# A change to a kernel

A Trainium2 kernel in raw Bass. Each change is traced through the code before it is run; then its result is given, and at the end why.

## The inputs

From the reference program:

~~~python
D_MODEL = 1024
BATCH = 1
SEQ = 2048
DEPTH = 1
DEC_BATCH = 8
DEC_SEQ = 1
PAST_LEN = 16384
PAGE_SIZE = 128
MIX_W = D_MODEL
H_A = D_MODEL // 256
DK = 128
DV = 128
W_A = H_A * DV
QKV_DIM = 2 * H_A * DK + H_A * DV
CONV_W = 4
DN_CHUNK = 64
W_B = MIX_W - W_A
H_B = 4
DH_B = W_B // H_B
GM_CHUNK = 128
D_FF = 4 * D_MODEL
OFF_G = QKV_DIM
OFF_A = OFF_G + W_A
OFF_B = OFF_A + H_A
OFF_U = OFF_B + H_A
OFF_V = OFF_U + W_B
PROJ_DIM = OFF_V + W_B
EPS = 1e-6
kernel_name = "hymba_gdn_gmlp_decode_step"
_drawn_inputs = setup_inputs
def setup_inputs(seed: int = 0) -> dict:
    key = jax.random.key(seed)
    ks = jax.random.split(key, 20)
    f32 = jnp.float32
    def nrm(k, shape, scale):
        return jax.random.normal(k, shape, f32) * scale
    dt = jnp.exp(jax.random.uniform(ks[8], (DEPTH, H_A), f32, math.log(1e-3), math.log(1e-1)))
    return {
        'x_prompt': nrm(ks[0], (BATCH, SEQ, D_MODEL), 1.0),
        'x_sample': nrm(ks[1], (DEC_BATCH, DEC_SEQ, D_MODEL), 1.0),
        'state_delta': nrm(ks[2], (DEPTH, DEC_BATCH, H_A, DK, DV), 0.05),
        'state_conv': nrm(ks[3], (DEPTH, DEC_BATCH, CONV_W - 1, QKV_DIM), 1.0),
        'norm_mix_g': 1.0 + nrm(ks[4], (DEPTH, D_MODEL), 0.05),
        'w_in': nrm(ks[5], (DEPTH, D_MODEL, PROJ_DIM), D_MODEL ** -0.5),
        'conv_w': nrm(ks[6], (DEPTH, CONV_W, QKV_DIM), CONV_W ** -0.5),
        'A_log': jnp.log(jax.random.uniform(ks[7], (DEPTH, H_A), f32, 1.0, 16.0)),
        'dt_bias': dt + jnp.log(-jnp.expm1(-dt)),
        'o_norm_g': 1.0 + nrm(ks[9], (DEPTH, DV), 0.05),
        'v_norm_g': 1.0 + nrm(ks[10], (DEPTH, W_B), 0.05),
        'w_s': nrm(ks[11], (DEPTH, H_B, GM_CHUNK, GM_CHUNK), GM_CHUNK ** -0.5),
        'b_s': 1.0 + nrm(ks[12], (DEPTH, H_B, GM_CHUNK), 0.1),
        'w_o': nrm(ks[13], (DEPTH, MIX_W, D_MODEL), MIX_W ** -0.5),
        'norm_ffn_g': 1.0 + nrm(ks[14], (DEPTH, D_MODEL), 0.05),
        'w_up': nrm(ks[15], (DEPTH, D_MODEL, D_FF), D_MODEL ** -0.5),
        'w_down': nrm(ks[16], (DEPTH, D_FF, D_MODEL), D_FF ** -0.5),
        'norm_f_g': 1.0 + nrm(ks[17], (D_MODEL,), 0.05),
    }
def setup_inputs(seed=0):
    import zlib
    import numpy as np
    out = dict(_drawn_inputs(seed))
    spreads = {}
    factors = {'o_norm_g': 3.177}
    for name, (base, spread) in spreads.items():
        noise = np.random.default_rng([zlib.crc32(name.encode()), seed]).standard_normal(out[name].shape)
        drawn = base * np.exp(spread * noise) if base else spread * noise
        out[name] = __import__('jax').numpy.asarray(drawn.astype(out[name].dtype))
    for name, factor in factors.items():
        out[name] = (out[name] * factor).astype(out[name].dtype)
    return out
~~~

## The kernel

This version passes the check below. Parts that the changes do not touch are left out, as marked.

~~~python
from contextlib import ExitStack
import concourse.bass as bass
from concourse import mybir
F32 = mybir.dt.float32
F32R = mybir.dt.float32r
I32 = mybir.dt.int32
ALU = mybir.AluOpType
ACT = mybir.ActivationFunctionType
AX = mybir.AxisListType
P = 128
D = 1024
KT = D // P
T = 2048
NCH = T // P
NS = 8
TW = T + NS
H = 4
DK = 128
HW = H * DK
QKV = 3 * HW
# ... lines 21 to 23 left out
NCONV = QKV // P
# ... lines 25 to 32 left out
def heads(ap, n=H):
    return ap.rearrange("p (h d) -> p h d", h=n)
# ... lines 35 to 38 left out
def wait(eng, sem, value):
    if isinstance(value, int) and value <= 0:
        return
    eng.wait_ge(sem, value)
class Own:
    def __init__(self, sem):
        self.sem, self.n = sem, 0
# ... lines 46 to 51 left out
def rsqrt(eng, sem, base, r, m, tmp, fused=False):
# ... lines 53 to 70 left out
    rsqrt(dve, sem, base, r, m, tmp, fused=True)
# ... lines 72 to 86 left out
    def scales(self, eng, pair, col, n=2, r=P):
# ... lines 88 to 92 left out
    def scaled(self, eng, pair, col, out, src, gain, r=P):
        eng.wait_ge(self.refined, (pair + 1) * RSQRT_STEPS)
        return eng.scalar_tensor_tensor(out=out, in0=src, scalar=self.rs[0:r, col:col + 1], in1=gain[0:r, :],
                                        op0=ALU.mult, op1=ALU.mult)
class Norm(Stats):
    def __init__(self, c, st, tag, gain, junk, xn, hi, lo, bank, two_banks):
        super().__init__(c, st, tag, junk)
        self.gain, self.xn, self.hi, self.lo, self.bank, self.two_banks = gain, xn, hi, lo, bank, two_banks
        self.xn_made, self.turned, self.hi_made, self.lo_made = (c.sem(tag + n) for n in
# ... lines 102 to 104 left out
    def turn(self, pe, m, k, r=P):
        pe.wait_ge(self.xn_made, m + 1)
        for half in range(2):
# ... lines 108 to 112 left out
            last.then_inc(self.turned, 1)
    def cut_hi(self, act, m, k, cols, r=P):
        for half in range(2):
            act.wait_ge(self.turned, m * 2 + half + 1)
            act.activation(self.hi[:, 4 * half:4 * half + 4, cols], heads(self.bank(k, half)[:, 0:4 * r]),
                           ACT.Copy).then_inc(self.hi_made, 1)
    def cut_lo(self, dve, m, k, cols, r=P):
        for half in range(2):
            dve.wait_ge(self.hi_made, m * 2 + half + 1)
            dve.tensor_tensor(self.lo[:, 4 * half:4 * half + 4, cols], heads(self.bank(k, half)[:, 0:4 * r]),
                              self.hi[:, 4 * half:4 * half + 4, cols].bitcast(F32), ALU.subtract).then_inc(self.lo_made, 1)
# ... lines 124 to 150 left out
def softplus_gates(c, st, ab_tok, rows, cols, a_log, dtb, g, beta, tag):
    sb, sem = st.sb, c.sem
# ... lines 153 to 163 left out
    def dve(eng):
        bc = lambda ap: ap.unsqueeze(1).to_broadcast(shape)
# ... lines 166 to 175 left out
        eng.tensor_scalar(g, x[:], -1.0, None, ALU.mult).then_inc(g_made, 1)
    return act, dve, g_made
NB5 = 5
# ... lines 179 to 184 stand in the diff
LAST_KEYS = 17
ROWS = [*range(8), None, *range(8, 16)]
NORM_GROUPS = [[0, 1], [2, 3], [4, 5], [6, 7], [8], [9, 10], [11, 12], [13, 14], [15, 16]]
# ... lines 188 to 193 left out
def steps_at():
    total = sum((HALF - 1 - j) * j for j in range(1, HALF - 1))
    tiles = range(LAST_KEYS + 1, NT)
    out, done, j = {t: [] for t in tiles}, 0, 1
    for n, t in enumerate(tiles):
        while j < HALF - 1 and (done < total * (n + 1) / len(tiles) or t == NT - 1):
            out[t].append(j)
            done += (HALF - 1 - j) * j
# ... lines 202 to 204 left out
def gates(c, io, st, bank, const_made):
    nc, sem = c.nc, c.sem
    al = st.sb("al_b", [P, H])
    dtb = st.sb("dtb_b", [P, H])
    ab_turned, sums, sums_copied, loaded = sem("ab_turned"), sem("sums"), sem("sums_copied"), sem("al_loaded")
# ... lines 210 to 221 left out
    def sp(eng, step):
        if step == 1:
            eng.dma_start(al[:], io["A_log"][0:1, :].to_broadcast([P, H])).then_inc(loaded, 16)
            eng.dma_start(dtb[:], io["dt_bias"][0:1, :].to_broadcast([P, H])).then_inc(loaded, 16)
        else:
            eng.wait_ge(gT_made, 1)
            eng.dma_start(io["g_dram"], gT[:]).then_inc(g_stored, 16)
# ... lines 229 to 242 left out
    def act(eng, step):
        if step == 1:
            eng.wait_ge(loaded, 32)
# ... lines 246 to 253 left out
        else:
            eng.wait_ge(g_turned, 1)
            eng.activation(gT[:], bank[0][0:NCH * H, P:2 * P], ACT.Copy).then_inc(gT_made, 1)
    def dve(eng, step):
        if step == 1:
            eng.wait_ge(loaded, 32)
# ... lines 260 to 270 left out
class Keys:
    def __init__(self, c, io, room, bank, ga_exp):
        self.c, self.io, self.bank, self.ga_exp = c, io, bank, ga_exp
        tile = lambda n: room[:, n * HW:(n + 1) * HW]
        self.kt, self.em, self.nm = [tile(0), tile(1)], [tile(2), tile(3)], [tile(4), tile(5)]
        self.blk = room[:, 0:HALF * HALF].rearrange("p (i j) -> p i j", j=HALF)
        self.part = c.ab_room[:, 0:1024]
        names = """kt_loaded0 kt_loaded1 em_loaded0 em_loaded1 n_stored0 n_stored1 kk_ready dif_made sel_made e_made diag_made ss_made ms_made rsqrt alpha_made negb_made n_made
            blk_loaded tb_made tb_stored negg_made""".split()
# ... lines 280 to 282 left out
        self.nv = io["n_dram"].rearrange("(b h c) (i j) -> b c i h j", b=2, h=H, j=HALF)
        self.pv = io["p_dram"].rearrange("(f p) t -> p f t", p=P)
    def load(self, sp, n):
        s = self.s
        wait(sp, s["kk_ready"], n - 1)
        sp.dma_start(heads(self.kt[n % 2]), self.pv[:, H:2 * H, n * P:(n + 1) * P]).then_inc(s[f"kt_loaded{n % 2}"], 16)
        wait(sp, s["n_made"], n - 1)
        sp.dma_start(self.em[n % 2], self.io["g_dram"][n * H:(n + 1) * H, :].rearrange("(a h) i -> a (h i)", a=1)
                     .to_broadcast([P, HW])).then_inc(s[f"em_loaded{n % 2}"], 16)
    def store(self, sp, n):
        sp.wait_ge(self.s["n_made"], n + 1)
        nm, stored = heads(self.nm[n % 2]), self.s[f"n_stored{n % 2}"]
        for b in range(2):
            at = slice(b * HALF, (b + 1) * HALF)
            sp.dma_start(self.nv[b, n], nm[at, :, at]).then_inc(stored, 16)
        sp.dma_start(self.io["n21_dram"][n].rearrange("i (h j) -> i h j", h=H), nm[HALF:P, :, 0:HALF]).then_inc(stored, 16)
    def load_blocks(self, sp):
# ... lines 300 to 309 stand in the diff
        pool.tensor_tensor(heads(em), heads(em), along(self.c.ga[:, n, 2, :]), ALU.subtract).then_inc(s["dif_made"], 1)
        pool.wait_ge(s["dif_made"], n + 1)
        pool.affine_select(out=heads(em), in_=heads(em), compare_op=ALU.is_ge, fill=NEVER, base=-1,
                           pattern=[[0, H], [-1, P]], channel_multiplier=1).then_inc(s["sel_made"], 1)
# ... lines 314 to 316 left out
    def products(self, pe, n):
        pe.wait_ge(self.s[f"kt_loaded{n % 2}"], 16 * (n // 2 + 1))
        wait(pe, self.s["n_made"], n - 1)
        for h in range(H):
            k = head(self.kt[n % 2], h)
# ... lines 322 to 347 left out
        if n == NCH - 1:
            dve.tensor_tensor(c.negg[:], c.negb[:], c.ga[:, :, 3, :], ALU.mult).then_inc(s["negg_made"], 1)
    def eliminate(self, dve, j):
# ... lines 351 to 356 stand in the diff
        part = self.part[:, 0:rows * cols].rearrange("p (i j) -> p i j", j=cols)
# ... lines 358 to 365 stand in the diff
    sb = st.sb
    h_hi = sb("h_hi", [P, KT, TW], F32R)
    h_lo = sb("h_lo", [P, KT, TW], F32R)
    w_raw = sb("w_raw", [P, 2, KT, P])
    w_hi = [sb(f"w_hi{i}", [P, KT, P], F32R) for i in range(2)]
    w_lo = [sb(f"w_lo{i}", [P, KT, P], F32R) for i in range(2)]
    line = sb("line", [P, 3 + T])
    y = sb("y", [P, T])
    room = sb("room", [P, HALF * HALF])[:, :]
# ... lines 375 to 379 left out
    cw_rows = slice(32, 60)
# ... lines 381 to 386 left out
    turned, hi_made, lo_made = sem("n_turned"), sem("n_hi_made"), sem("n_lo_made")
# ... lines 388 to 391 left out
    p_ready = sem("p_ready")
# ... lines 393 to 401 left out
    keys = Keys(c, io, room, (psum[5], psum[6]), ga_exp)
# ... lines 403 to 416 left out
    with nc.Block() as block:
        @block.sync
        def _(eng):
# ... lines 420 to 427 left out
            eng.dma_start(gain, io["norm_mix_g"][0:1, :].to_broadcast([P, D])).then_inc(gain_loaded, 16)
# ... lines 429 to 439 left out
            for t in range(NT):
                eng.wait_ge(wlo_made, t + 1)
                if t + 2 < NT:
# ... lines 443 to 452 left out
                for n in KEYS_AT.get(t + 1, []):
                    if n == 0:
                        eng.wait_ge(y_stored, 16 * H)
                    keys.load(eng, n)
                for n in KEYS_AT.get(t, []):
# ... lines 458 to 464 stand in the diff
            identity(c, eng, const_made)
            for g, group in enumerate(NORM_GROUPS):
                cols, r = slice(group[0], group[-1] + 1), rows_of(group[0])
                eng.wait_ge(squared, group[-1] + 1)
# ... lines 469 to 472 left out
            for n in range(NCH):
                keys.decay(eng, n)
        @block.scalar
        def _(eng):
# ... lines 477 to 484 left out
            def cut_hi(i):
                r = rows_of(i)
                for half in range(2):
                    n = 2 * i + half
                    eng.wait_ge(turned, n + 1)
                    eng.activation(h_hi[:, 4 * half:4 * half + 4, cols_of(i)], heads(n_banks[n % 3][:, 0:4 * r]),
                                   ACT.Copy).then_inc(hi_made, 1)
            def split_hi(t):
# ... lines 493 to 495 left out
                else:
                    wait(eng, p_ready, (t - 2) * NB5)
                m = width(t)
                eng.activation(w_hi[t % 2][:, :, 0:m], w_raw[:, t % 2, :, 0:m], ACT.Copy).then_inc(whi_made, 1)
            def copy_ab(g):
                cols = blocks()[g][1]
                eng.wait_ge(ab_ready, g + 1)
                eng.activation(c.ab[:, cols], psum[7][0:2 * H, 0:cols.stop - cols.start], ACT.Copy).then_inc(ab_free, 1)
# ... lines 504 to 516 left out
            for t in range(1, NT):
# ... lines 518 to 526 left out
                for g, cols, bank in blocks():
                    eng.wait_ge(p_ready, (t - 1) * NB5 + g + 1)
# ... lines 529 to 543 left out
        def _(eng):
            def normalise(i):
                group = next(g for g, members in enumerate(NORM_GROUPS) if i in members)
                r = rows_of(i)
                eng.wait_ge(refined, (group + 1) * RSQRT_STEPS)
                eng.scalar_tensor_tensor(out=xn[0:r, i % 2, :], in0=source(i), scalar=rs[0:r, i:i + 1], in1=gain[0:r, :],
                                         op0=ALU.mult, op1=ALU.mult).then_inc(xn_made, 1)
            def cut_lo(i):
                r = rows_of(i)
                for half in range(2):
                    n = 2 * i + half
                    eng.wait_ge(hi_made, n + 1)
                    eng.tensor_tensor(h_lo[:, 4 * half:4 * half + 4, cols_of(i)], heads(n_banks[n % 3][:, 0:4 * r]),
                                      h_hi[:, 4 * half:4 * half + 4, cols_of(i)].bitcast(F32), ALU.subtract).then_inc(lo_made, 1)
            def split_lo(t):
                eng.wait_ge(whi_made, t + 1)
                m = width(t)
                eng.tensor_tensor(w_lo[t % 2][:, :, 0:m], w_raw[:, t % 2, :, 0:m], w_hi[t % 2][:, :, 0:m].bitcast(F32),
                                  ALU.subtract).then_inc(wlo_made, 1)
# ... lines 563 to 603 left out
        def _(eng):
            def turn(i):
                r = rows_of(i)
                eng.wait_ge(xn_made, i + 1)
                for half in range(2):
# ... lines 609 to 613 left out
                    last.then_inc(turned, 1)
            def product(t, g):
# ... lines 616 to 622 left out
                three_pass(eng, bank, [(w_hi[s][:, k, 0:m], w_lo[s][:, k, 0:m], h_hi[:, k, cols], h_lo[:, k, cols])
                                       for k in range(KT)]).then_inc(p_ready if t else ab_ready, 1)
# ... lines 625 to 638 left out
            for t in range(2, NT):
# ... lines 640 to 646 left out
                    g_pe(eng, t)
                for n in KEYS_AT.get(t, []):
                    keys.products(eng, n)
def mix_constants(c, io, ws):
    nc, sem, psum = c.nc, c.sem, c.psum
    loaded, masked, turned, copied = sem("ws_loaded"), sem("ws_masked"), sem("ws_turned"), sem("ws_copied")
    def sp(eng):
        eng.dma_start(ws, io["w_s"][0].rearrange("h i j -> i h j")).then_inc(loaded, 16)
        eng.dma_start(c.b_row[:], io["b_s"].rearrange("a h i -> a (h i)").to_broadcast([P, HW])).then_inc(loaded, 16)
        eng.dma_start(c.o_gain[:], io["o_norm_g"][0:1, :].to_broadcast([P, P])).then_inc(loaded, 16)
        eng.dma_start(c.v_gain[:], io["v_norm_g"][0:1, :].to_broadcast([P, HW])).then_inc(loaded, 16)
    def pool(eng):
        eng.wait_ge(loaded, 64)
        eng.affine_select(out=ws, in_=ws, compare_op=ALU.is_ge, fill=0.0, base=0,
                          pattern=[[0, H], [-1, P]], channel_multiplier=1).then_inc(masked, 1)
    def pe(eng):
        eng.wait_ge(masked, 1)
        for h in range(H):
            last = eng.transpose(head(psum[3], h), ws[:, h, :], c.ident[:])
        last.then_inc(turned, 1)
    def dve(eng):
        eng.wait_ge(turned, 1)
# ... lines 669 to 682 stand in the diff
        return [sb(f"{name}{i}", list(shape), dt) for i in range(2)]
    kt, qt, qe, kd, gg, ut = (two(n) for n in ("kt", "qt", "qe", "kd", "gg", "ut"))
    vraw, graw, braw, av, qkm, vbn = (sb(n, [P, HW]) for n in ("vraw", "graw", "braw", "av", "qkm", "vbn"))
    junk, junk_q, vt, gt, gb, dif, emQ, eg = (sb(n, [P, HW]) for n in ("junk", "junk_q", "vt", "gt", "gb", "dif", "emQ", "eg"))
    U, R, w, oa, ob = (sb(n, [P, HW]) for n in ("U", "R", "w", "oa", "ob"))
    T64, N21 = two("T64", (P, H * HALF)), two("N21", (P, H * HALF))
    xs = sb("xs", [HALF, H * HALF])
    ssq, ss8, oss = sb("mx_ssq", [P, H]), sb("mx_ss8", [P, 1]), sb("mx_oss", [P, H])
# ... lines 691 to 697 stand in the diff
        x1_stored0 x1_stored1 delta_stored         zeroed
        pt_v pt_g pt_b pt_q pt_k qk_ready x_ready y_ready p_ready gm_ready w_ready o_ready sd_ready oT_ready wo_ready
        x1_made oTa_lo oTb_lo ob_sum u_turned u_final r_made ms_made rsqrt epsq_made vbn_made av_made
        qkm_made oa_part s_updated
        xs_made oTa_hi oTb_hi eg_made v_copied g_copied q_squared vb_squared kd_made e_made w_made o_squared
        oa_made dif_made sel_made ob_made qe_made gg_made""".split()
    s = {n: sem("m_" + n) for n in names}
    pv = io["p_dram"].rearrange("(f p) t -> p f t", p=P)
    tv = io["t_dram"].rearrange("(b h c) (i j) -> b c i h j", b=2, h=H, j=HALF)
    rows_of = lambda n: slice(n * P, (n + 1) * P)
    def stages(n):
        return [x if 0 <= x < NCH else None for x in (n, n - 1, n - 2)]
    def raw_tile(f, group):
        return pv[:, group * H:(group + 1) * H, rows_of(f)]
# ... lines 712 to 715 left out
    def by_head(pe, bank, lhsT, rhs, opens=True, closes=True, group=False):
        for h in range(H):
            last = pe.matmul(head(bank, h), head(lhsT, h), head(rhs, h), start=(h == 0 if group else True) and opens,
                             stop=(h == H - 1 if group else True) and closes, skip_group_check=group)
        return last
    def pe_out(pe, o, half, part):
        hi, lo, bank, cols = oT_hi[o % 2], oT_lo[o % 2], (bG, bH)[half], slice(half * 512, (half + 1) * 512)
        if (o, half, part) == (0, 0, 0):
            pe.wait_ge(wo_lo_made, KT)
# ... lines 725 to 733 left out
    def pe_pass(pe, n):
# ... lines 735 to 738 left out
        if L:
# ... lines 740 to 743 left out
            by_head(pe, bO, kt[q % 2], S).then_inc(s["p_ready"], 1)
# ... lines 745 to 749 left out
        if F:
            pe.wait_ge(s["v_loaded"], 16 * (f + 1))
            wait(pe, s["q_squared"], f)
            turn(pe, bD, vraw).then_inc(s["pt_v"], 1)
            pe.wait_ge(s["gate_loaded"], 16 * (f + 1))
            wait(pe, s["qkm_made"], f)
            turn(pe, bE, graw).then_inc(s["pt_g"], 1)
# ... lines 757 to 764 left out
        if L:
            pe.wait_ge(s["qe_made"], q + 1)
            by_head(pe, bO, qe[q % 2], S, closes=False, group=True)
            pe.wait_ge(s["w_made"], q + 1)
            pe.wait_ge(s["qkm_made"], q + 1)
            by_head(pe, bO, qkm, w, opens=False, group=True).then_inc(s["o_ready"], 1)
            pe.wait_ge(s["kd_made"], q + 1)
            by_head(pe, bX, kd[q % 2], w).then_inc(s["sd_ready"], 1)
        if F:
            pe.wait_ge(s["qt_loaded"], 16 * (f + 1))
            pe.wait_ge(s["v_copied"], f + 1)
            turn(pe, bD, qt[f % 2]).then_inc(s["pt_q"], 1)
            pe.wait_ge(s["kt_loaded"], 16 * (f + 1))
            pe.wait_ge(s["g_copied"], f + 1)
            turn(pe, bE, kt[f % 2]).then_inc(s["pt_k"], 1)
            pe.wait_ge(s["vb_loaded"], 16 * (f + 1))
            if L:
                pe.wait_ge(s["ob_sum"], q + 1)
            turn(pe, bF, braw).then_inc(s["pt_b"], 1)
            pe.wait_ge(s["n21_loaded"], 16 * (f + 1))
            pe.wait_ge(s["u_turned"], f + 1)
            for h in range(H):
                last = pe.matmul(head(bY[0:HALF, :], h, HALF), head(N21[f % 2][HALF:P, :], h, HALF), head(U, h)[HALF:P, HALF:P],
                                 start=True, stop=True)
            last.then_inc(s["x_ready"], 1)
        if O:
            pe_out(pe, o, 1, 1)
        if F:
            pe.wait_ge(s["kd_made"], f + 1)
            by_head(pe, bE, kt[f % 2], qt[f % 2]).then_inc(s["qk_ready"], 1)
            pe.wait_ge(s["xs_made"], f + 1)
            for h in range(H):
                last = pe.matmul(head(bY[0:HALF, :], h, HALF), head(T64[f % 2][0:HALF, :], h, HALF), head(xs[:, :], h, HALF),
                                 start=True, stop=True)
            last.then_inc(s["y_ready"], 1)
    def x1_add(dve, o, half):
        cols = slice(half * 512, (half + 1) * 512)
# ... lines 802 to 804 left out
        dve.tensor_tensor(x1[o % 2][:, cols], (bG, bH)[half], xres[o % 2][:, cols], ALU.add).then_inc(s["x1_made"], 1)
    def build_u(dve, f):
        t = heads(T64[f % 2][:])
        u = heads(U[:])
        q32 = HALF // 2
        for b in range(2):
# ... lines 811 to 813 left out
            low, up = b * HALF + q32, b * HALF
            ins = dve.transpose(u[up:up + q32, :, low:low + q32], t[low:low + q32, :, 0:q32])
        ins.then_inc(s["u_turned"], 1)
    def dve_pass(dve, n):
# ... lines 818 to 821 left out
        if L:
            dve.wait_ge(s["p_ready"], q + 1)
# ... lines 824 to 828 left out
        if O:
            dve.wait_ge(s["oTa_hi"], o + 1)
            dve.tensor_tensor(oT_lo[o % 2][:, 0:H, :], heads(bX), oT_hi[o % 2][:, 0:H, :].bitcast(F32),
                              ALU.subtract).then_inc(s["oTa_lo"], 1)
        if L:
            dve.wait_ge(s["gm_ready"], q + 1)
            wait(dve, s["oTb_lo"], q)
            dve.tensor_tensor(ob[:], bF, c.b_row[:], ALU.add).then_inc(s["ob_sum"], 1)
        if F:
            dve.wait_ge(s["t64_loaded"], 32 * (f + 1))
            if L:
                dve.wait_ge(s["w_ready"], q + 1)
            if f == 0:
                dve.wait_ge(s["zeroed"], 3)
            build_u(dve, f)
        if O:
            x1_add(dve, o, 0)
        if L:
            dve.wait_ge(s["oTb_hi"], q + 1)
            dve.tensor_tensor(oT_lo[q % 2][:, H:KT, :], heads(ob[:]), oT_hi[q % 2][:, H:KT, :].bitcast(F32),
                              ALU.subtract).then_inc(s["oTb_lo"], 1)
# ... lines 850 to 858 left out
        if F:
            dve.wait_ge(s["vb_squared"], f + 1)
            dve.tensor_scalar(ms[:, H:H + 1], ss8[:], 1.0 / HW, EPS, ALU.mult, ALU.add).then_inc(s["ms_made"], 1)
        if F or L:
            dve.wait_ge(s["ms_made"], n + min(n + 1, NCH))
            dve_rsqrt(dve, s["rsqrt"], n * DVE_RSQRT_STEPS, rs[:], ms[:], rt[:])
        if L:
            wait(dve, s["oT_ready"], q)
            dve.tensor_tensor(heads(oa[:]), heads(bO), along(rs[:, 0:H]), ALU.mult).then_inc(s["oa_part"], 1)
        if F:
            dve.scalar_tensor_tensor(out=vbn[:], in0=bF, scalar=rs[:, H:H + 1], in1=c.v_gain[:],
                                     op0=ALU.mult, op1=ALU.mult).then_inc(s["vbn_made"], 1)
            dve.wait_ge(s["v_copied"], f + 1)
            dve.tensor_tensor(heads(av[:]), heads(vt[:]), along(c.alpha[:, f, :]), ALU.mult).then_inc(s["av_made"], 1)
            dve.wait_ge(s["q_squared"], f + 1)
            dve.tensor_scalar(epsq[f % 2][:], ssq[:], EPS, DK * EPS, ALU.add, ALU.mult).then_inc(s["epsq_made"], 1)
        if F:
            dve.wait_ge(s["qk_ready"], f + 1)
# ... lines 877 to 880 left out
            dve.wait_ge(s["y_ready"], f + 1)
            dve.tensor_copy(heads(U[0:HALF, :])[:, :, HALF:P], heads(bY[0:HALF, 0:H * HALF])).then_inc(s["u_final"], 1)
    def act_pass(act, n):
        f, q, o = stages(n)
        F, L, O = f is not None, q is not None, o is not None
        if F:
            act.wait_ge(s["gb_loaded"], 16 * (f + 1))
            wait(act, s["qe_made"], f)
            act.activation(eg[:], gb[:], ACT.Exp).then_inc(s["eg_made"], 1)
            act.wait_ge(s["sel_made"], f + 1)
            act.activation(emQ[:], emQ[:], ACT.Exp).then_inc(s["e_made"], 1)
        if O:
            act.wait_ge(s["oT_ready"], o + 1)
            wait(act, s["wo_ready"], 2 * (o - 1))
            act.activation(oT_hi[o % 2][:, 0:H, :], heads(bX), ACT.Copy).then_inc(s["oTa_hi"], 1)
        if F:
            act.wait_ge(s["pt_v"], f + 1)
            wait(act, s["av_made"], f)
            act.activation(vt[:], bD, ACT.Copy).then_inc(s["v_copied"], 1)
            act.wait_ge(s["pt_g"], f + 1)
            wait(act, s["gg_made"], f)
            act.activation(gt[:], bE, ACT.Copy).then_inc(s["g_copied"], 1)
        if L:
            act.wait_ge(s["w_ready"], q + 1)
            wait(act, s["sd_ready"], q)
            act.activation(w[:], bY, ACT.Copy).then_inc(s["w_made"], 1)
            act.wait_ge(s["ob_made"], q + 1)
            wait(act, s["wo_ready"], 2 * (q - 1))
            act.activation(oT_hi[q % 2][:, H:KT, :], heads(ob[:]), ACT.Copy).then_inc(s["oTb_hi"], 1)
# ... lines 910 to 913 left out
        if F:
# ... lines 915 to 918 left out
            act.wait_ge(s["pt_b"], f + 1)
# ... lines 920 to 927 left out
            act.activation(xs[:], bY[0:HALF, 0:H * HALF], ACT.Copy).then_inc(s["xs_made"], 1)
    def pool_pass(pool, n):
# ... lines 930 to 934 left out
        if F:
            pool.wait_ge(s["gb_loaded"], 16 * (f + 1))
            pool.tensor_tensor(heads(dif[:]), heads(gb[:]), along(ga[:, f, 2, :]), ALU.subtract).then_inc(s["dif_made"], 1)
            pool.wait_ge(s["dif_made"], f + 1)
            wait(pool, s["qkm_made"], f)
            pool.affine_select(out=heads(emQ[:]), in_=heads(dif[:]), compare_op=ALU.is_ge, fill=-NEVER, base=0,
                               pattern=[[0, H], [1, P]], channel_multiplier=-1).then_inc(s["sel_made"], 1)
            pool.wait_ge(s["eg_made"], f + 1)
            pool.wait_ge(s["qt_loaded"], 16 * (f + 1))
            if f >= 2:
                pool.wait_ge(s["o_ready"], f - 1)
            pool.tensor_tensor(qe[f % 2][:], qt[f % 2][:], eg[:], ALU.mult).then_inc(s["qe_made"], 1)
        if L:
            pool.wait_ge(s["ob_sum"], q + 1)
            pool.wait_ge(s["ut_loaded"], 16 * (q + 1))
            pool.tensor_tensor(ob[:], ob[:], ut[q % 2][:], ALU.mult).then_inc(s["ob_made"], 1)
        if F:
# ... lines 952 to 978 stand in the diff
            sp.wait_ge(s["x1_made"], 2 * (n - 2))
# ... lines 980 to 987 stand in the diff
            wait(sp, s["ob_made"], n - 1)
# ... lines 989 to 1012 stand in the diff
            sp.wait_ge(s["x1_stored1"], 8 * NCH)
# ... lines 1014 to 1031 stand in the diff
        @block.scalar
        def _(act):
            for n in range(PASSES):
                act_pass(act, n)
                if n < 2:
                    for k in range(4 * n, 4 * n + 4):
# ... lines 1038 to 1046 stand in the diff
    sb = st.sb
    N = NS
    names = """states_loaded small_loaded acc_made silu_made raw_turned turned ab_turned tok_made squared ms_made
        rsqrt knT_ready kT_made kv_ready qs_ready egb_made s_decayed delta_made outer_ready outer_added o_summed osq oms_made
        o_made oT_ready oT_hi_made oT_lo_made y_ready stored rows_made rest_made eg_ready eg_made masks_made""".split()
# ... lines 1052 to 1056 left out
    acc, part = sb("s_acc", [P, NCONV, N]), sb("s_part", [P, NCONV, N])
    qkvT, gateT = sb("s_qkvT", [P, NCONV, N]), sb("s_gateT", [P, H, N])
    rows = sb("s_rows", [N, QKV])
    prow = sb("s_prow", [3, QKV])
    tok = [sb(f"s_tok{i}", [N, HW]) for i in range(6)]
    sq = sb("s_sq", [N, 3 * HW])
# ... lines 1063 to 1080 left out
    with nc.Block() as block:
        @block.sync
        def _(eng):
            eng.dma_start(al[:], io["A_log"][0:1, :].to_broadcast([N, H])).then_inc(s["small_loaded"], 16)
            eng.dma_start(dtb[:], io["dt_bias"][0:1, :].to_broadcast([N, H])).then_inc(s["small_loaded"], 16)
# ... lines 1086 to 1092 left out
            eng.dma_start(io["new_conv_sample"][0, :, 2, :], rows[:]).then_inc(s["stored"], 16)
# ... lines 1094 to 1100 left out
        def _(pe):
# ... lines 1102 to 1115 left out
            last.then_inc(s["turned"], 1)
# ... lines 1117 to 1121 left out
            pe.wait_ge(s["eg_made"], 1)
# ... lines 1123 to 1148 left out
            for half in range(2):
                cols = slice(half * 512, (half + 1) * 512)
                three_pass(pe, y_banks[half], [(oT_hi[:, k, :], oT_lo[:, k, :], c.wo_hi[:, k, cols], c.wo_lo[:, k, cols])
                                               for k in range(KT)]).then_inc(s["y_ready"], 1)
# ... lines 1153 to 1163 left out
        def _(act):
# ... lines 1165 to 1170 left out
            act.wait_ge(s["turned"], 1)
            for i, bk in enumerate((0, 1, 5)):
                act.activation(sq[:, i * HW:(i + 1) * HW], bank[bk], ACT.Square).then_inc(s["squared"], 1)
            act.wait_ge(g_made, 1)
            own_a.did(act, act.activation(eg[:], g[:, 0, :], ACT.Exp))
            act.activation(egm[:, 0, :], eg[:], ACT.Copy).then_inc(s["rest_made"], 1)
            act.wait_ge(s["o_summed"], 1)
            act.activation(sq[:, 0:HW], o[:], ACT.Square).then_inc(s["osq"], 1)
            act.wait_ge(s["oT_ready"], 1)
            act.activation(oT_hi[:], psum[7][:, 0:KT * N].rearrange("p (k t) -> p k t", k=KT), ACT.Copy).then_inc(s["oT_hi_made"], 1)
        @block.vector
        def _(dve):
# ... lines 1183 to 1190 left out
            dve.tensor_tensor(acc[:], acc[:], part[:], ALU.add).then_inc(s["acc_made"], 1)
            dve.wait_ge(s["raw_turned"], 1)
            for i in range(3):
                dve.tensor_copy(rows[:, i * 512:(i + 1) * 512], bank[i]).then_inc(s["rows_made"], 1)
# ... lines 1195 to 1202 left out
            dve.tensor_scalar(ms[:, 8:9], ss[:, 8:9], 1.0 / HW, EPS, ALU.mult, ALU.add).then_inc(s["ms_made"], 1)
# ... lines 1204 to 1214 left out
            dve.tensor_tensor(egm[:], eg[:].unsqueeze(1).to_broadcast([N, N, H]), along(i8, H), ALU.mult).then_inc(s["eg_made"], 1)
# ... lines 1216 to 1258 left out
            dve.tensor_tensor(oT_lo[:], psum[7][:, 0:KT * N].rearrange("p (k t) -> p k t", k=KT), oT_hi[:].bitcast(F32),
                              ALU.subtract).then_inc(s["oT_lo_made"], 1)
            for u in range(4):
                update(u)
            for half in range(2):
                cols = slice(half * 512, (half + 1) * 512)
                dve.wait_ge(s["y_ready"], half + 1)
# ... lines 1266 to 1268 left out
def ffn(c, io, stack):
    nc, sem, psum = c.nc, c.sem, c.psum
# ... lines 1271 to 1322 left out
    with nc.Block() as block:
        @block.sync
        def _(eng):
# ... lines 1326 to 1339 left out
            eng.dma_start(gain[:], io["norm_ffn_g"][0:1, :].to_broadcast([P, D])).then_inc(s["gain_loaded"], 16)
# ... lines 1341 to 1348 left out
            eng.dma_start(fgain[:], io["norm_f_g"].rearrange("(a d) -> a d", a=1).to_broadcast([P, D])).then_inc(s["fgain_loaded"], 16)
# ... lines 1350 to 1383 left out
        def _(pool):
# ... lines 1385 to 1389 left out
            for pair in range(2):
                finals[0].scales(pool, pair, 2 * pair)
                for m in (2 * pair, 2 * pair + 1):
                    row = slot(0, m)
                    pool.tensor_tensor(row, row, finals[0].rs[:, m:m + 1].to_broadcast([P, D]), ALU.mult).then_inc(row_scaled, 1)
# ... lines 1395 to 1405 left out
        def _(act):
            def up_hi_cut(t, p):
                act.wait_ge(up_loaded[p], (t - p) * 8 + 16)
                wait(act, s["z_ready"], (t - 1) * NZ + 1)
                act.activation(up_hi[p][:], up_raw[:, p], ACT.Copy).then_inc(s["up_hi_made"], 1)
            def group(blk, gi, par, last):
                for j in range(GH):
# ... lines 1413 to 1416 left out
                    act.wait_ge(s["y_ready"], outputs_before(blk, gi) + 1)
# ... lines 1418 to 1479 left out
        def _(dve):
# ... lines 1481 to 1487 left out
            def group(blk, gi, par, last):
# ... lines 1489 to 1561 left out
        def _(pe):
# ... lines 1563 to 1595 left out
            def group(blk, gi, par):
# ... lines 1597 to 1610 left out
            pe.sem_inc(s["y_ready"], 1)
# ... lines 1612 to 1635 left out
def build(nc, named):
    with ExitStack() as stack:
        c, io = Shared(), named
        c.nc = nc
        zeroing = []
        def done(st):
# ... lines 1642 to 1646 left out
            def sem(name):
                mine.append(st.enter_context(nc.semaphore(name)))
                return mine[-1]
# ... lines 1650 to 1665 left out
        io["g_dram"] = nc.dram_tensor("g_dram", (NCH * H, P), F32).ap()
        io["n_dram"] = nc.dram_tensor("n_dram", (2 * H * NCH, HALF * HALF), F32).ap()
        io["n21_dram"] = nc.dram_tensor("n21_dram", (NCH, HALF, H * HALF), F32).ap()
        io["t_dram"] = nc.dram_tensor("t_dram", (2 * H * NCH, HALF * HALF), F32).ap()
        c.psum = [stack.enter_context(nc.psum_tensor(f"bank{i}", [P, 512], F32)) for i in range(8)]
# ... lines 1671 to 1695 left out
                c.o_gain = k2.sb("o_gain", [P, P])
                c.v_gain = k2.sb("v_gain", [P, HW])
                c.wo_hi = k2.sb("wo_hi", [P, KT, D], F32R)
                c.wo_lo = k2.sb("wo_lo", [P, KT, D], F32R)
# ... lines 1700 to 1723 left out
    arrays, io = {}, {}
# ... lines 1725 to 1727 left out
        io[name] = nc.dram_tensor(f"in_{name}_dram", a.shape, _mybir.dt.from_np(a.dtype), kind="ExternalInput").ap()
    for name, shape in _OUTS:
        io[name] = nc.dram_tensor(f"out_{name}_dram", shape, _mybir.dt.float32, kind="ExternalOutput").ap()
# ... lines 1731 to 1733 left out
~~~

## The check

Each version is built for the chip and then run in the instruction-level simulator with its race detector on. The run must end, and the outputs must be finite and agree with the reference within bounds. A version can fail by a data race, a semaphore race, a deadlock, NaN or inf, wrong values, a read of memory that it has not written, or a refusal by the build. The simulator fills memory that was never written with NaN and refuses most reads of bytes that still belong to an earlier tile.

## Change 1, to the kernel above

~~~diff
--- before.py
+++ after.py
@@ -179,6 +179,7 @@
 WB = 412
 HALF = P // 2
 NEVER = 1000.0
+EARLY_ROWS = 48
 TILES = [None] + [*range(4, 8), *range(0, 4), *range(8, 12), *range(20, 24), *range(12, 16), *range(16, 20)]
 NT = len(TILES)
 KEYS_AT = {**{6 + n: [n] for n in range(7)}, **{13 + n: [7 + 2 * n, 8 + 2 * n] for n in range(4)}, 17: [15]}
@@ -300,10 +301,10 @@
         sp.wait_ge(self.s["n_stored0"], 24 * NCH)
         sp.wait_ge(self.s["n_stored1"], 24 * NCH)
         sp.dma_start(self.blk.rearrange("p i j -> p (i j)"), self.io["n_dram"]).then_inc(self.s["blk_loaded"], 16)
-    def store_blocks(self, sp):
-        sp.wait_ge(self.s["tb_made"], 1)
-        sp.dma_start(self.io["t_dram"], self.blk.rearrange("p i j -> p (i j)")).then_inc(self.s["tb_stored"], 16)
-        sp.wait_ge(self.s["tb_stored"], 16)
+    def store_blocks(self, sp, part):
+        rows = (slice(0, EARLY_ROWS), slice(EARLY_ROWS, HALF))[part]
+        sp.wait_ge(self.s["tb_made"], 1 + part)
+        sp.dma_start(self.io["t_dram"].rearrange("p (i j) -> p i j", j=HALF)[:, rows, :], self.blk[:, rows, :]).then_inc(self.s["tb_stored"], 16)
     def decay(self, pool, n):
         em, s = self.em[n % 2], self.s
         pool.wait_ge(s[f"em_loaded{n % 2}"], 16 * (n // 2 + 1))
@@ -351,6 +352,7 @@
         blk, s = self.blk, self.s
         if j == 1:
             dve.wait_ge(s["blk_loaded"], 16)
+            dve.memset(self.blk.rearrange("p i j -> p (i j)")[:, 0:HALF * HALF:HALF + 1], 1.0)
         rows, cols = HALF - 1 - j, j
         col = blk[:, j + 1:HALF, j:j + 1].to_broadcast([P, rows, cols])
         row = blk[:, j:j + 1, 0:j].to_broadcast([P, rows, cols])
@@ -358,8 +360,8 @@
         below = blk[:, j + 1:HALF, 0:j]
         self.own.did(dve, dve.tensor_tensor(part, col, row, ALU.mult))
         self.own.did(dve, dve.tensor_tensor(below, below, part, ALU.add))
-        if j == HALF - 2:
-            dve.memset(self.blk.rearrange("p i j -> p (i j)")[:, 0:HALF * HALF:HALF + 1], 1.0).then_inc(s["tb_made"], 1)
+        if j in (EARLY_ROWS - 2, HALF - 2):
+            dve.sem_inc(s["tb_made"], 1)
 def project(c, io, stack):
     nc, sem, psum = c.nc, c.sem, c.psum
     st = Stage(nc, stack)
@@ -458,7 +460,10 @@
                     keys.store(eng, n)
                 if t == LAST_KEYS:
                     keys.load_blocks(eng)
-            keys.store_blocks(eng)
+                if t == NT - 2:
+                    keys.store_blocks(eng, 0)
+            keys.store_blocks(eng, 1)
+            eng.wait_ge(keys.s["tb_stored"], 32)
             eng.wait_ge(y_stored, NF * 16)
         @block.gpsimd
         def _(eng):
@@ -669,14 +674,14 @@
         eng.tensor_copy(c.wsT[:], psum[3][:, :]).then_inc(copied, 1)
     return sp, pool, pe, dve, copied
 PASSES = NCH + 2
-PART = 2 * KT * 3 // 4
+WO_ROOMS = 4
 def mix(c, io, stack):
     nc, sem, psum = c.nc, c.sem, c.psum
     st = Stage(nc, stack)
     sb = st.sb
     sqo = sb("sqo", [P, HW])
     w_sp, w_pool, w_pe, w_dve, ws_copied = mix_constants(c, io, heads(sqo[:]))
-    wo_loaded = [sem("wo_loaded0"), sem("wo_loaded1")]
+    wo_loaded = [sem(f"wo_loaded{i}") for i in range(WO_ROOMS)]
     wo_hi_made, wo_lo_made = sem("wo_hi_made"), sem("wo_lo_made")
     bX, bY, bO, bD, bE, bF, bG, bH = (b[:, :] for b in psum)
     def two(name, shape=(P, HW), dt=F32):
@@ -691,7 +696,7 @@
     ms, rt, rs = (sb("mx_" + n, [P, H + 1]) for n in ("ms", "rt", "rs"))
     epsq = two("mx_epsq", (P, H))
     xres, x1 = two("xres", (P, D)), two("x1", (P, D))
-    wo_raw = (x1[1][:], xres[1][:])
+    wo_raw = (x1[0][:], xres[0][:], x1[1][:], xres[1][:])
     oT_hi, oT_lo = two("oT_hi", (P, KT, P), F32R), two("oT_lo", (P, KT, P), F32R)
     S, ga = c.S, c.ga
     names = """kt_loaded qt_loaded v_loaded gate_loaded vb_loaded ut_loaded gb_loaded t64_loaded n21_loaded xres_loaded0 xres_loaded1
@@ -952,27 +957,38 @@
             pool.wait_ge(s["g_copied"], f + 1)
             pool.tensor_tensor(heads(gg[f % 2][:]), heads(gt[:]), across(c.o_gain[:]), ALU.mult).then_inc(s["gg_made"], 1)
     def load_raw(sp, f):
-        wait(sp, s["u_turned"], f - 1)
-        wait(sp, s["y_ready"], f - 1)
-        for b in range(2):
-            sp.dma_start(heads(T64[f % 2][b * HALF:(b + 1) * HALF, :]), tv[b, f]).then_inc(s["t64_loaded"], 16)
-        sp.dma_start(N21[f % 2][HALF:P, :], io["n21_dram"][f]).then_inc(s["n21_loaded"], 16)
-        wait(sp, s["qk_ready"], f - 1)
-        wait(sp, s["qe_made"], f - 1)
-        sp.dma_start(heads(qt[f % 2][:]), raw_tile(f, 0)).then_inc(s["qt_loaded"], 16)
-        wait(sp, s["dif_made"], f)
-        wait(sp, s["eg_made"], f)
-        sp.dma_start(gb[:], io["g_dram"][f * H:(f + 1) * H, :].rearrange("(a h) i -> a (h i)", a=1)
-                     .to_broadcast([P, HW])).then_inc(s["gb_loaded"], 16)
-        wait(sp, s["p_ready"], f - 1)
-        sp.dma_start(heads(kt[f % 2][:]), raw_tile(f, 1)).then_inc(s["kt_loaded"], 16)
-        for tile, group, loaded, turned in ((vraw, 2, "v_loaded", "pt_v"), (graw, 3, "gate_loaded", "pt_g"),
-                                            (braw, 5, "vb_loaded", "pt_b")):
-            wait(sp, s[turned], f)
+        def turned_tile(tile, group, loaded, done):
+            wait(sp, s[done], f)
             sp.dma_start(heads(tile[:]), raw_tile(f, group)).then_inc(s[loaded], 16)
+        def inverse():
+            wait(sp, s["u_turned"], f - 1)
+            wait(sp, s["y_ready"], f - 1)
+            for b in range(2):
+                sp.dma_start(heads(T64[f % 2][b * HALF:(b + 1) * HALF, :]), tv[b, f]).then_inc(s["t64_loaded"], 16)
+            sp.dma_start(N21[f % 2][HALF:P, :], io["n21_dram"][f]).then_inc(s["n21_loaded"], 16)
+        def queries():
+            wait(sp, s["qk_ready"], f - 1)
+            wait(sp, s["qe_made"], f - 1)
+            sp.dma_start(heads(qt[f % 2][:]), raw_tile(f, 0)).then_inc(s["qt_loaded"], 16)
+        def decay():
+            wait(sp, s["dif_made"], f)
+            wait(sp, s["eg_made"], f)
+            sp.dma_start(gb[:], io["g_dram"][f * H:(f + 1) * H, :].rearrange("(a h) i -> a (h i)", a=1)
+                         .to_broadcast([P, HW])).then_inc(s["gb_loaded"], 16)
+        def keys_tile():
+            wait(sp, s["p_ready"], f - 1)
+            sp.dma_start(heads(kt[f % 2][:]), raw_tile(f, 1)).then_inc(s["kt_loaded"], 16)
+        def values():
+            turned_tile(vraw, 2, "v_loaded", "pt_v")
+            turned_tile(graw, 3, "gate_loaded", "pt_g")
+        def gmlp_rows():
+            turned_tile(braw, 5, "vb_loaded", "pt_b")
+        for part in ((values, queries, keys_tile, gmlp_rows, decay, inverse) if f == 0 else
+                     (inverse, queries, decay, keys_tile, values, gmlp_rows)):
+            part()
     def load_w_o(sp, k):
-        wait(sp, wo_lo_made, k - 1)
-        sp.dma_start(wo_raw[k % 2], io["w_o"][0, k * P:(k + 1) * P, :]).then_inc(wo_loaded[k % 2], 16)
+        wait(sp, wo_lo_made, k - WO_ROOMS + 1)
+        sp.dma_start(wo_raw[k % WO_ROOMS], io["w_o"][0, k * P:(k + 1) * P, :]).then_inc(wo_loaded[k % WO_ROOMS], 16)
     def sp_pass(sp, n):
         f, q, o = stages(n)
         if n >= 3:
@@ -980,8 +996,8 @@
             sp.dma_start(io["x1_dram"][rows_of(n - 3), :], x1[(n - 3) % 2][:]).then_inc(s[f"x1_stored{(n - 3) % 2}"], 16)
         if 1 <= n <= NCH:
             r = n - 1
-            if r == 1:
-                sp.wait_ge(wo_lo_made, KT)
+            if r < 2:
+                sp.wait_ge(wo_lo_made, KT - 3 + 2 * r)
             wait(sp, s["x1_made"], 2 * (r - 1))
             sp.dma_start(xres[r % 2][:], io["x_prompt"][0, rows_of(r), :]).then_inc(s[f"xres_loaded{r % 2}"], 16)
         if n < NCH:
@@ -989,24 +1005,24 @@
             sp.dma_start(heads(ut[n % 2][:]), raw_tile(n, 4)).then_inc(s["ut_loaded"], 16)
         if n + 1 < NCH:
             load_raw(sp, n + 1)
-        if n < 2:
-            for k in (range(2, 6) if n == 0 else range(6, KT)):
-                load_w_o(sp, k)
     def cut_w_o_hi(act, k):
-        act.wait_ge(wo_loaded[k % 2], 16 * (k // 2) + 16)
-        act.activation(c.wo_hi[:, k, :], wo_raw[k % 2], ACT.Copy).then_inc(wo_hi_made, 1)
+        act.wait_ge(wo_loaded[k % WO_ROOMS], 16 * (k // WO_ROOMS) + 16)
+        act.activation(c.wo_hi[:, k, :], wo_raw[k % WO_ROOMS], ACT.Copy).then_inc(wo_hi_made, 1)
     def cut_w_o_lo(dve, k):
         dve.wait_ge(wo_hi_made, k + 1)
-        dve.tensor_tensor(c.wo_lo[:, k, :], wo_raw[k % 2], c.wo_hi[:, k, :].bitcast(F32), ALU.subtract).then_inc(wo_lo_made, 1)
+        dve.tensor_tensor(c.wo_lo[:, k, :], wo_raw[k % WO_ROOMS], c.wo_hi[:, k, :].bitcast(F32), ALU.subtract).then_inc(wo_lo_made, 1)
     with nc.Block() as block:
         @block.sync
         def _(sp):
             load_raw(sp, 0)
             w_sp(sp)
-            load_w_o(sp, 0)
-            load_w_o(sp, 1)
+            for k in range(WO_ROOMS):
+                load_w_o(sp, k)
             for n in range(PASSES + 1):
                 sp_pass(sp, n)
+                if n == 0:
+                    for k in range(WO_ROOMS, KT):
+                        load_w_o(sp, k)
             sp.wait_ge(s["s_updated"], NCH)
             sp.dma_start(io["new_delta_prompt"][0, 0].rearrange("h k v -> k h v"), heads(S[:])).then_inc(s["delta_stored"], 16)
             sp.wait_ge(s["x1_stored0"], 8 * NCH)
@@ -1014,18 +1030,20 @@
             sp.wait_ge(s["delta_stored"], 16)
         @block.tensor
         def _(pe):
-            w_pe(pe)
-            pe.wait_ge(ws_copied, 1)
             for n in range(PASSES):
                 pe_pass(pe, n)
+                if n == 0:
+                    w_pe(pe)
+                    pe.wait_ge(ws_copied, 1)
         @block.vector
         def _(dve):
             dve.memset(S[:], 0.0).then_inc(s["zeroed"], 1)
             dve.memset(U[:], 0.0).then_inc(s["zeroed"], 1)
             dve.memset(ms[:], 1.0).then_inc(s["zeroed"], 1)
-            w_dve(dve)
             for n in range(PASSES + 1):
                 dve_pass(dve, n)
+                if n == 0:
+                    w_dve(dve)
                 if n < 2:
                     for k in range(4 * n, 4 * n + 4):
                         cut_w_o_lo(dve, k)
@@ -1038,9 +1056,10 @@
                         cut_w_o_hi(act, k)
         @block.gpsimd
         def _(pool):
-            w_pool(pool)
             for n in range(PASSES):
                 pool_pass(pool, n)
+                if n == 0:
+                    w_pool(pool)
 def sample(c, io, stack):
     nc, sem, psum = c.nc, c.sem, c.psum
     st = Stage(nc, stack)
~~~

### Trace

1. The hunks in order.
 - Constant `EARLY_ROWS = 48`.
 - `store_blocks` is split by rows of `blk` into two DMAs, waiting `tb_made` 1 and 2, with `tb_stored` reaching 32.
 - `eliminate`: the diagonal memset moves to j == 1; `dve.sem_inc(tb_made)` at j = 46 and j = 62.
 - sync in `project`: part 0 at t = NT - 2, part 1 after the loop, then `tb_stored` 32.
 - `mix`: four `wo_loaded` semaphores; `wo_raw` = x1[0], xres[0], x1[1], xres[1].
 - `load_raw`: the same loads, reordered for f == 0.
 - `load_w_o` waits `k - WO_ROOMS + 1`; the xres loads wait `KT - 3 + 2 * r`.
 - The cuts index `k % 4`; pieces 4..7 are loaded after `sp_pass(0)`.
 - `w_pe`, `w_dve` and `w_pool` move behind pass 0 of their engines (bank bD, `sqo`, `c.wsT`, and the wait on `loaded`).

2. Are rows 0..47 final when part 0 is stored? Step j writes `blk[:, j + 1:HALF, 0:j]`. Row 47 is last written at j = 46. Steps j >= 47 write rows 48 and up, so they only read what the DMA reads. Part 1 takes rows 48..63, final after j = 62. The two row ranges are disjoint in `blk` and in `t_dram`.

3. Is the bare `dve.sem_inc` early? It is attached to no engine instruction, and the Trainium skill's PSUM page warns that a sequencer increment is no completion signal. Here it follows `self.own.did(...)`, whose body is left out. The sample code runs `own_a.did(act, ...eg...)` and then reads `eg` on the same engine, which suggests that `did` waits for completion. With that, the increment follows the last add. The memset at j = 1 carries no increment of its own, but it precedes all those instructions on the strict-FIFO Vector queue. The diagonal (i, i) lies outside `col`, `row` and `below` at every j. No fault is shown here.

4. Can sync stall at t = NT - 2 = 23? NT is 25, and `steps_at` spreads 41664 units over t = 18..24. The cumulative work through j = 41 is 30422, past the t = 22 target of 29760. Through j = 46 it is 34592, below the t = 23 target of 35712. So j = 46 runs among the steps of t = 23. The w_raw load for t = 24 was issued at t = 22. The Vector body of the loop is left out, so its exact position is not visible; no printed line closes a cycle.

5. Room arithmetic. Piece k sits in room k % 4, and piece 4 reuses room 0 after `wo_lo_made` >= 1, meaning piece 0 is cut. Piece 7 waits for 4, meaning piece 3 is cut. The semaphore value for piece 5 is 16 * 1 + 16 = 32 on `wo_loaded1`, its second load. These hold.

6. Now the release of the rooms to the xres loads. In `sp_pass(1)`, r = 0, the wait is `wo_lo_made` >= 8 - 3 + 0 = 5, and the DMA then writes `xres[0]`. Rooms: 4 -> x1[0], 5 -> xres[0], 6 -> x1[1], 7 -> xres[1]. `cut_w_o_lo(dve, k)` increments once per piece, so the value 5 means that pieces 0..4 are cut. Piece 5, the one in `xres[0]`, is cut only at value 6.
 For r = 1 the wait is 8 - 3 + 2 = 7, which covers pieces 0..6; piece 7 in `xres[1]` needs 8.

7. Does another wait cover piece 5? The line between is `wait(sp, s["x1_made"], 0)`, a no-op. Sync itself issued the load of piece 5 earlier but never waited for it, and queue order is not completion order. On Vector, after `dve_pass(1)`, the loop runs cut 4, then cut 5. The fifth increment releases the xres[0] DMA while cut 5 is still to read `wo_raw[1]`. Nothing orders the DMA write after that read. The same holds for ScalarE's `cut_w_o_hi(5)`: value 5 implies `wo_hi_made` >= 5 only, which says nothing of the sixth cut. This is a data race, and it recurs with xres[1] and piece 7.

8. The moved constants. `w_pool` held `eng.wait_ge(loaded, 64)`, ahead of everything on GpSimd. Who else needs it? `pool_pass(0)` contains
 `pool.tensor_tensor(heads(gg[f % 2][:]), heads(gt[:]), across(c.o_gain[:]), ALU.mult)`.
 `c.o_gain` is written by the third DMA of `w_sp`, which increments only `loaded`. That semaphore is local to `mix_constants`, and the return line gives out only `copied`. The read is now preceded by `g_copied`, which chains to `gate_loaded`, a DMA issued before `w_sp`. No printed wait orders the o_gain landing before the read in pass 0.

9. The same on Vector. `w_dve` waited `turned`, which came through `masked` from `loaded` 64. Now `dve_pass(0)` reaches `scalar_tensor_tensor(out=vbn[:], in0=bF, ..., in1=c.v_gain[:], ...)` first. Its waits concern `t64_loaded`, `zeroed`, `vb_squared`, `ms_made` and the rsqrt steps, none of which the printed lines tie to the v_gain DMA. It is a second read unordered with a DMA write. `c.b_row` is first read under `if L`, at n = 1, behind `w_dve`, so it stays ordered.

10. Is bank bD safe for the late `w_pe`? In pass 0 PE turns `vraw` and `qt` into bD. Before `y_ready` PE waits `xs_made`, made by ScalarE at the end of its pass. The q square that frees bD is in left-out ScalarE lines; if it stands before xs, FIFO order covers it. PE waits `ws_copied` before pass 1 reuses bD. The buffer `sqo` holds ws; its other writer is not printed, and by its name it squares o, whose `o_ready` for chunk 0 comes in PE pass 1, after `w_pe`. Nothing fails visibly.

11. Deadlock? `load_raw(1)` inside `sp_pass(0)` waits `dif_made`, `eg_made`, `pt_v`, `pt_g` and `pt_b` at 1. All of them come from pass 0 with tile 0 already issued. The loads of pieces 4..7 wait for `wo_lo_made` 1..4, made after `dve_pass(0)` and `w_dve`, whose chain is `pool_pass(0)`, `w_pool`, `w_pe`. `sp_pass(1)` waits for 5, made after `dve_pass(1)`, which takes tile 1 and ut 0, both loaded in `sp_pass(0)`. No cycle appears.

12. Weighing. The earliest fault is the read of `c.o_gain` on GpSimd in pass 0, with `c.v_gain` on Vector beside it: DMA writes that nothing orders before the reads. If a read really came before the landing it would meet bytes that the DMA had not written yet, but the missing order exists on every schedule and the race detector looks for it. The xres[0] and xres[1] loads, released one cut early, are an independent race. The forecast is a data race.

Verdict before the run: it fails with a data race (chance of passing: 3 in 100).

### Result

The version failed with a semaphore race.

~~~text
SemaphoreRace: SP (I-5939) increments semaphore 184:m_t64_loaded from 32 to 48 and is not ordered after DVE (I-8557)'s wait for it >= 32, which can be met by SP (I-5927) (incremented it to 16), SP (I-5928) (incremented it to 32) and also by SP (I-5928) (incremented it to 32) and this update: on hardware the wait may pass after either.
~~~

## Trying a fix

SP I-5927 and I-5928 are the two `T64` loads of tile 0; I-5939 is the first of tile 1. Exactly ten DMAs lie between: N21, four from `w_sp`, four `load_w_o`, one `ut`. No SP wait does: `wait(sp, s["u_turned"], f - 1)` is empty at f = 1. The increment to 48 could therefore replace I-5927's, passing DVE's `32 * (f + 1)` wait with half the tile missing. Putting `inverse` last for f == 0 only cut the distance from fourteen DMAs. SP must wait for `x_ready` at f: PE reaches it after `n21_loaded` and `u_turned`, so N21 is covered too. Steps 7, 8 and 9 name separate missing orders, mended here through `wo_lo_made` and `loaded`.

~~~diff
--- before.py
+++ after.py
@@ -673,5 +673,5 @@
         eng.wait_ge(turned, 1)
         eng.tensor_copy(c.wsT[:], psum[3][:, :]).then_inc(copied, 1)
-    return sp, pool, pe, dve, copied
+    return sp, pool, pe, dve, copied, loaded
 PASSES = NCH + 2
 WO_ROOMS = 4
@@ -681,5 +681,5 @@
     sb = st.sb
     sqo = sb("sqo", [P, HW])
-    w_sp, w_pool, w_pe, w_dve, ws_copied = mix_constants(c, io, heads(sqo[:]))
+    w_sp, w_pool, w_pe, w_dve, ws_copied, constants_loaded = mix_constants(c, io, heads(sqo[:]))
     wo_loaded = [sem(f"wo_loaded{i}") for i in range(WO_ROOMS)]
     wo_hi_made, wo_lo_made = sem("wo_hi_made"), sem("wo_lo_made")
@@ -872,4 +872,6 @@
             dve.tensor_tensor(heads(oa[:]), heads(bO), along(rs[:, 0:H]), ALU.mult).then_inc(s["oa_part"], 1)
         if F:
+            if f == 0:
+                dve.wait_ge(constants_loaded, 64)
             dve.scalar_tensor_tensor(out=vbn[:], in0=bF, scalar=rs[:, H:H + 1], in1=c.v_gain[:],
                                      op0=ALU.mult, op1=ALU.mult).then_inc(s["vbn_made"], 1)
@@ -956,4 +958,6 @@
         if F:
             pool.wait_ge(s["g_copied"], f + 1)
+            if f == 0:
+                pool.wait_ge(constants_loaded, 64)
             pool.tensor_tensor(heads(gg[f % 2][:]), heads(gt[:]), across(c.o_gain[:]), ALU.mult).then_inc(s["gg_made"], 1)
     def load_raw(sp, f):
@@ -962,5 +966,5 @@
             sp.dma_start(heads(tile[:]), raw_tile(f, group)).then_inc(s[loaded], 16)
         def inverse():
-            wait(sp, s["u_turned"], f - 1)
+            wait(sp, s["x_ready"], f)
             wait(sp, s["y_ready"], f - 1)
             for b in range(2):
@@ -998,5 +1002,5 @@
             r = n - 1
             if r < 2:
-                sp.wait_ge(wo_lo_made, KT - 3 + 2 * r)
+                sp.wait_ge(wo_lo_made, KT - 2 + 2 * r)
             wait(sp, s["x1_made"], 2 * (r - 1))
             sp.dma_start(xres[r % 2][:], io["x_prompt"][0, rows_of(r), :]).then_inc(s[f"xres_loaded{r % 2}"], 16)
~~~

Waiting for `x_ready` at f puts the next T64 and N21 increments after the waits of the tile before. Pass f - 1 uses loads issued earlier, and `load_raw` already waits for `pt_b` at f, so no cycle appears. Waits of 64 order the gains; 6 and 8 release pieces 5 and 7. The remaining risk lies in left-out lines, chiefly the late reuse of bD and `sqo`; a pass is likelier than not. Chance of passing: 77 in 100.

The patched version passed the check.

The pass confirms the patch as a whole, not on a chip; the waits for the gains and `xres` had no run alone. It cures the fault, and the load of `qt`, which had the same gap at f = 1, now stands behind the same wait. `x_ready` at f gives up issuing tile f's T64 and N21, and the loads behind them on Sync, during the earlier part of pass f - 1; semaphores per slot for the double-buffered tiles would keep that. "only cut the distance from fourteen DMAs": moving `inverse` alone leaves eight, and two more `load_w_o` make ten.

## Why change 1 failed

A wait for a count is safe only if each increment outside its count that could replace a counted one follows the wait, or follows the increments that it counted. Sync's program order gives neither. Before the change no printed Sync wait separated tiles 0 and 1 either. What spared that version was not tested; in it `w_dve`, which waits through `turned` and `masked` for constants that Sync issued after tile 0's T64 loads, stood ahead of Vector's wait. A chip could be harmed: the Trainium skill's DMA page reports stale reads when two in-flight DMAs share a semaphore.

The trace in hindsight. Step 12 and the verdict forecast a data race, but the run ended with a semaphore race. Step 11 listed `load_raw(1)` as waiting for `dif_made`, `eg_made`, `pt_v`, `pt_g` and `pt_b`, and used them only to exclude deadlock. It never asked which DMAs go out before those waits. Asking what holds tile 1's increments of `t64_loaded` back until Vector's wait for 32, or until tile 0's two increments, would have shown the gap; step 7 had already stated that queue order is not completion order.

The other findings were real gaps in order, though not the one reported. For `c.o_gain` and `c.v_gain` (steps 8 and 9) the patched version makes both readers wait for `constants_loaded` at 64 in pass 0. For the early xres release (steps 6 and 7) it waits `KT - 2 + 2 * r`, giving 6 and 8, so pieces 5 and 7 are cut first. Whether the checker would have reported either was not run. Step 7 misquoted one value: for r = 0 the `x1_made` wait is for -2, not 0, which is a no-op all the same.

To carry over. When a change reorders DMA loads or moves the waits around them, check for each semaphore shared by several trips whether a later trip's increment is ordered after the earlier trip's wait, or after the increments that this wait counted. Include the first trips, where `f - 1` waits vanish.
